# Output projection loop reordered across the tensor and vector engines; last expert block's down product done in plain fp32

A Trainium2 kernel in raw Bass, reviewed for correctness before it was run.

## The reference

~~~python
import math
import jax, jax.numpy as jnp
from jax import lax
import numpy as np
D_MODEL = 1024
BATCH = 1
SEQ = 1024
DEPTH = 1
ATTN_HEADS = 4
ATTN_QK_DIM = 64
ATTN_V_DIM = 2 * ATTN_QK_DIM
ATTN_WIDTH = ATTN_HEADS * ATTN_V_DIM
QK_COLS = ATTN_HEADS * ATTN_QK_DIM
Q_BLOCK = 128
CONV_WIDTH = D_MODEL // 4
CONV_KERNEL = 31
SSM_WIDTH = D_MODEL // 4
SSM_GROUP = 16
SSM_GROUPS = SSM_WIDTH // SSM_GROUP
SSM_STATE = 64
MIX_WIDTH = ATTN_WIDTH + CONV_WIDTH + SSM_WIDTH
IN_COLS = 4 * QK_COLS + ATTN_WIDTH + 2 * CONV_WIDTH + SSM_WIDTH
REL_BUCKETS = 32
REL_MAX_EXACT = REL_BUCKETS // 2
REL_MAX_DIST = 128
N_EXPERT_GROUPS = 4
EXPERTS_PER_GROUP = 8
N_EXPERTS = N_EXPERT_GROUPS * EXPERTS_PER_GROUP
TOP_K_IN_GROUP = 2
EXPERT_FF = D_MODEL // 2
MOE_BLOCK = 256
RMS_EPS = 1e-6
LN_EPS = 1e-5
kernel_name = "hymba_diffattn_conformer_s5_hmoe"
def rms_norm(x, g):
    xf = x.astype(jnp.float32)
    y = xf * lax.rsqrt(jnp.mean(xf * xf, axis=-1, keepdims=True) + RMS_EPS)
    return (y * g.astype(jnp.float32)).astype(x.dtype)
def layer_norm(x, g, b):
    xf = x.astype(jnp.float32)
    mu = jnp.mean(xf, axis=-1, keepdims=True)
    var = jnp.mean(jnp.square(xf - mu), axis=-1, keepdims=True)
    y = (xf - mu) * lax.rsqrt(var + LN_EPS)
    return (y * g.astype(jnp.float32) + b.astype(jnp.float32)).astype(x.dtype)
def rel_bucket(rel):
    n = jnp.maximum(rel, 0)
    nf = jnp.maximum(n, 1).astype(jnp.float32)
    large = REL_MAX_EXACT + (jnp.log(nf / REL_MAX_EXACT) / math.log(REL_MAX_DIST / REL_MAX_EXACT)
                             * (REL_BUCKETS - REL_MAX_EXACT)).astype(jnp.int32)
    large = jnp.minimum(large, REL_BUCKETS - 1)
    return jnp.where(n < REL_MAX_EXACT, n, large)
def diff_attention(q1, q2, k1, k2, v, lam, rel_table):
    B, L, H, dk = q1.shape
    n_blk = L // Q_BLOCK
    scale = dk ** -0.5
    kpos = jnp.arange(L)
    def block(i):
        start = i * Q_BLOCK
        q1b = lax.dynamic_slice_in_dim(q1, start, Q_BLOCK, axis=1)
        q2b = lax.dynamic_slice_in_dim(q2, start, Q_BLOCK, axis=1)
        rel = (start + jnp.arange(Q_BLOCK))[:, None] - kpos[None, :]
        bias = jnp.transpose(rel_table[rel_bucket(rel)], (2, 0, 1)).astype(jnp.float32)
        causal = rel >= 0
        def probs(qb, k):
            s = jnp.einsum('bqhd,bkhd->bhqk', qb, k).astype(jnp.float32) * scale + bias
            return jax.nn.softmax(jnp.where(causal, s, -1e30), axis=-1)
        p = probs(q1b, k1) - lam * probs(q2b, k2)
        return jnp.einsum('bhqk,bkhd->bqhd', p.astype(v.dtype), v)
    out = lax.map(block, jnp.arange(n_blk))
    return jnp.moveaxis(out, 0, 1).reshape(B, L, H, v.shape[-1])
def conformer_conv(u, conv_w, conv_b, ln_g, ln_b):
    a, gate = jnp.split(u, 2, axis=-1)
    h = a * jax.nn.sigmoid(gate)
    h = lax.conv_general_dilated(h, conv_w[:, None, :], window_strides=(1,),
                                 padding=[(CONV_KERNEL - 1, 0)],
                                 dimension_numbers=('NWC', 'WIO', 'NWC'),
                                 feature_group_count=CONV_WIDTH) + conv_b
    h = layer_norm(h, ln_g, ln_b)
    return jax.nn.silu(h)
def _ssm_combine(e1, e2):
    ar1, ai1, br1, bi1 = e1
    ar2, ai2, br2, bi2 = e2
    ar = ar2 * ar1 - ai2 * ai1
    ai = ar2 * ai1 + ai2 * ar1
    br = ar2 * br1 - ai2 * bi1 + br2
    bi = ar2 * bi1 + ai2 * br1 + bi2
    return (ar, ai, br, bi)
def s5_ssm(u, lam_re, lam_im, log_dt, b_re, b_im, c_re, c_im, d, glu_w, glu_b):
    f32 = jnp.float32
    Bsz, L, _ = u.shape
    uf = u.astype(f32).reshape(Bsz, L, SSM_GROUPS, SSM_GROUP)
    dt = jnp.exp(log_dt.astype(f32))[:, None]
    lr, li = lam_re.astype(f32), lam_im.astype(f32)
    mag = jnp.exp(lr * dt)
    ar, ai = mag * jnp.cos(li * dt), mag * jnp.sin(li * dt)
    den = lr * lr + li * li
    zr = ((ar - 1.0) * lr + ai * li) / den
    zi = (ai * lr - (ar - 1.0) * li) / den
    bre, bim = b_re.astype(f32), b_im.astype(f32)
    bbr = zr[..., None] * bre - zi[..., None] * bim
    bbi = zr[..., None] * bim + zi[..., None] * bre
    bu_re = jnp.einsum('blgh,gph->blgp', uf, bbr)
    bu_im = jnp.einsum('blgh,gph->blgp', uf, bbi)
    a_re = jnp.broadcast_to(ar, (1, L, SSM_GROUPS, SSM_STATE))
    a_im = jnp.broadcast_to(ai, (1, L, SSM_GROUPS, SSM_STATE))
    _, _, x_re, x_im = lax.associative_scan(_ssm_combine, (a_re, a_im, bu_re, bu_im), axis=1)
    y = (jnp.einsum('blgp,ghp->blgh', x_re, c_re.astype(f32))
         - jnp.einsum('blgp,ghp->blgh', x_im, c_im.astype(f32))
         + uf * d.astype(f32).reshape(SSM_GROUPS, SSM_GROUP))
    g = jax.nn.gelu(y.reshape(Bsz, L, SSM_WIDTH))
    out = g * jax.nn.sigmoid(g @ glu_w.astype(f32) + glu_b.astype(f32))
    return out.astype(u.dtype)
def hierarchical_moe(h, gw, gb, ew, eb, w_gate, w_up, w_down):
    f32 = jnp.float32
    T, D = h.shape
    g_logits = (h @ gw).astype(f32) + gb.astype(f32)
    g_prob = jax.nn.softmax(g_logits, axis=-1)
    g_idx = jnp.argmax(g_logits, axis=-1)
    g_p = jnp.take_along_axis(g_prob, g_idx[:, None], axis=1)
    e_logits = ((h @ ew).astype(f32) + eb.astype(f32)).reshape(T, N_EXPERT_GROUPS, EXPERTS_PER_GROUP)
    e_logits = jnp.take_along_axis(e_logits, g_idx[:, None, None], axis=1)[:, 0]
    top_v, top_i = lax.top_k(e_logits, TOP_K_IN_GROUP)
    gate = g_p * jax.nn.softmax(top_v, axis=-1)
    expert = g_idx[:, None].astype(jnp.int32) * EXPERTS_PER_GROUP + top_i.astype(jnp.int32)
    S = T * TOP_K_IN_GROUP
    flat_e = expert.reshape(S)
    flat_tok = jnp.repeat(jnp.arange(T, dtype=jnp.int32), TOP_K_IN_GROUP)
    flat_w = gate.reshape(S)
    order = jnp.argsort(flat_e)
    se, st, sw = flat_e[order], flat_tok[order], flat_w[order]
    counts = jnp.bincount(flat_e, length=N_EXPERTS)
    padded = (counts + MOE_BLOCK - 1) // MOE_BLOCK * MOE_BLOCK
    start = jnp.cumsum(counts) - counts
    pend = jnp.cumsum(padded)
    pstart = pend - padded
    dest = pstart[se] + jnp.arange(S) - start[se]
    n_blocks = -(-S // MOE_BLOCK) + N_EXPERTS
    P = n_blocks * MOE_BLOCK
    tok_pad = jnp.full((P,), T, jnp.int32).at[dest].set(st)
    w_pad = jnp.zeros((P,), f32).at[dest].set(sw)
    blk_e = jnp.minimum(jnp.searchsorted(pend, jnp.arange(n_blocks) * MOE_BLOCK, side='right'),
                        N_EXPERTS - 1)
    h_ext = jnp.concatenate([h, jnp.zeros((1, D), h.dtype)], axis=0)
    def expert_block(args):
        tok, e = args
        xb = h_ext[tok]
        act = jax.nn.silu(xb @ w_gate[e]) * (xb @ w_up[e])
        return act @ w_down[e]
    yb = lax.map(expert_block, (tok_pad.reshape(n_blocks, MOE_BLOCK), blk_e))
    yb = yb.reshape(P, D) * w_pad[:, None].astype(h.dtype)
    return jnp.zeros((T + 1, D), h.dtype).at[tok_pad].add(yb)[:T]
def setup_inputs(seed: int = 0) -> dict:
    key = jax.random.key(seed)
    ks = iter(jax.random.split(key, 48))
    f32 = jnp.float32
    def nrm(shape, scale):
        return scale * jax.random.normal(next(ks), shape, f32)
    G, P, H = SSM_GROUPS, SSM_STATE, SSM_GROUP
    n_idx = jnp.arange(P, dtype=f32)
    return {
        "x": nrm((BATCH, SEQ, D_MODEL), 1.0),
        "rel_bias": nrm((REL_BUCKETS, ATTN_HEADS), 0.1),
        "ln1_g": 1.0 + nrm((DEPTH, D_MODEL), 0.02),
        "w_in": nrm((DEPTH, D_MODEL, IN_COLS), D_MODEL ** -0.5),
        "lam_q1": nrm((DEPTH, ATTN_QK_DIM), 0.1),
        "lam_k1": nrm((DEPTH, ATTN_QK_DIM), 0.1),
        "lam_q2": nrm((DEPTH, ATTN_QK_DIM), 0.1),
        "lam_k2": nrm((DEPTH, ATTN_QK_DIM), 0.1),
        "subln_g": 1.0 + nrm((DEPTH, ATTN_V_DIM), 0.02),
        "conv_w": nrm((DEPTH, CONV_KERNEL, CONV_WIDTH), CONV_KERNEL ** -0.5),
        "conv_b": nrm((DEPTH, CONV_WIDTH), 0.02),
        "conv_ln_g": 1.0 + nrm((DEPTH, CONV_WIDTH), 0.02),
        "conv_ln_b": nrm((DEPTH, CONV_WIDTH), 0.02),
        "ssm_lam_re": -0.5 + nrm((DEPTH, G, P), 0.01),
        "ssm_lam_im": math.pi * n_idx + nrm((DEPTH, G, P), 0.01),
        "ssm_log_dt": jax.random.uniform(next(ks), (DEPTH, G), f32, math.log(1e-3), math.log(1e-1)),
        "ssm_b_re": nrm((DEPTH, G, P, H), (2 * H) ** -0.5),
        "ssm_b_im": nrm((DEPTH, G, P, H), (2 * H) ** -0.5),
        "ssm_c_re": nrm((DEPTH, G, H, P), P ** -0.5),
        "ssm_c_im": nrm((DEPTH, G, H, P), P ** -0.5),
        "ssm_d": nrm((DEPTH, SSM_WIDTH), 1.0),
        "ssm_glu_w": nrm((DEPTH, SSM_WIDTH, SSM_WIDTH), SSM_WIDTH ** -0.5),
        "ssm_glu_b": nrm((DEPTH, SSM_WIDTH), 0.02),
        "w_out": nrm((DEPTH, MIX_WIDTH, D_MODEL), MIX_WIDTH ** -0.5),
        "ln2_g": 1.0 + nrm((DEPTH, D_MODEL), 0.02),
        "group_router_w": nrm((DEPTH, D_MODEL, N_EXPERT_GROUPS), D_MODEL ** -0.5),
        "group_router_b": nrm((DEPTH, N_EXPERT_GROUPS), 0.01),
        "expert_router_w": nrm((DEPTH, D_MODEL, N_EXPERTS), D_MODEL ** -0.5),
        "expert_router_b": nrm((DEPTH, N_EXPERTS), 0.01),
        "w_gate": nrm((DEPTH, N_EXPERTS, D_MODEL, EXPERT_FF), D_MODEL ** -0.5),
        "w_up": nrm((DEPTH, N_EXPERTS, D_MODEL, EXPERT_FF), D_MODEL ** -0.5),
        "w_down": nrm((DEPTH, N_EXPERTS, EXPERT_FF, D_MODEL), EXPERT_FF ** -0.5),
        "final_g": 1.0 + nrm((D_MODEL,), 0.02),
    }
def reference(x, rel_bias, ln1_g, w_in, lam_q1, lam_k1, lam_q2, lam_k2, subln_g,
              conv_w, conv_b, conv_ln_g, conv_ln_b,
              ssm_lam_re, ssm_lam_im, ssm_log_dt, ssm_b_re, ssm_b_im, ssm_c_re, ssm_c_im,
              ssm_d, ssm_glu_w, ssm_glu_b, w_out, ln2_g,
              group_router_w, group_router_b, expert_router_w, expert_router_b,
              w_gate, w_up, w_down, final_g):
    B, L, D = x.shape
    splits = np.cumsum([QK_COLS, QK_COLS, QK_COLS, QK_COLS, ATTN_WIDTH, 2 * CONV_WIDTH]).tolist()
    for l in range(DEPTH):
        h = rms_norm(x, ln1_g[l])
        proj = h @ w_in[l]
        q1, q2, k1, k2, v, conv_in, ssm_in = jnp.split(proj, splits, axis=-1)
        q1, q2, k1, k2 = (t.reshape(B, L, ATTN_HEADS, ATTN_QK_DIM) for t in (q1, q2, k1, k2))
        v = v.reshape(B, L, ATTN_HEADS, ATTN_V_DIM)
        lam_init = 0.8 - 0.6 * math.exp(-0.3 * l)
        lam = (jnp.exp(jnp.sum(lam_q1[l].astype(jnp.float32) * lam_k1[l].astype(jnp.float32)))
               - jnp.exp(jnp.sum(lam_q2[l].astype(jnp.float32) * lam_k2[l].astype(jnp.float32)))
               + lam_init)
        a = diff_attention(q1, q2, k1, k2, v, lam, rel_bias)
        a = (rms_norm(a, subln_g[l]) * (1.0 - lam_init)).reshape(B, L, ATTN_WIDTH)
        c = conformer_conv(conv_in, conv_w[l], conv_b[l], conv_ln_g[l], conv_ln_b[l])
        s = s5_ssm(ssm_in, ssm_lam_re[l], ssm_lam_im[l], ssm_log_dt[l], ssm_b_re[l], ssm_b_im[l],
                   ssm_c_re[l], ssm_c_im[l], ssm_d[l], ssm_glu_w[l], ssm_glu_b[l])
        x = x + jnp.concatenate([a, c, s], axis=-1) @ w_out[l]
        h2 = rms_norm(x, ln2_g[l]).reshape(B * L, D)
        x = x + hierarchical_moe(h2, group_router_w[l], group_router_b[l], expert_router_w[l],
                                 expert_router_b[l], w_gate[l], w_up[l], w_down[l]).reshape(B, L, D)
    return rms_norm(x, final_g)
_drawn_inputs = setup_inputs
def setup_inputs(seed=0):
    import zlib
    import numpy as np
    out = dict(_drawn_inputs(seed))
    spreads = {}
    factors = {'subln_g': 9.376,
     'conv_b': 2.67,
     'conv_ln_g': 14.276,
     'conv_ln_b': 15.813,
     'ssm_lam_re': 200.0,
     'ssm_b_im': 88.424,
     'ssm_c_re': 101.4,
     'ssm_glu_b': 64.0,
     'group_router_b': 25.639,
     'expert_router_b': 19.473,
     'final_g': 20.889,
     'ssm_lam_im': 30.0,
     'ssm_log_dt': 35.192,
     'ssm_b_re': 64.0,
     'ssm_c_im': 64.0,
     'ln2_g': 4.487}
    for name, (base, spread) in spreads.items():
        noise = np.random.default_rng([zlib.crc32(name.encode()), seed]).standard_normal(out[name].shape)
        drawn = base * np.exp(spread * noise) if base else spread * noise
        out[name] = __import__('jax').numpy.asarray(drawn.astype(out[name].dtype))
    for name, factor in factors.items():
        out[name] = (out[name] * factor).astype(out[name].dtype)
    return out
~~~

## The kernel before

This version passed the check below.

Parts that the change does not touch are left out, as marked.

~~~python
import math
from contextlib import ExitStack
import numpy as np
import concourse.bass as bass
import concourse.mybir as mybir
from concourse.mybir import ActivationFunctionType as ACT
from concourse.mybir import AluOpType as ALU
from concourse.mybir import AxisListType as AX
F32 = mybir.dt.float32
BF16 = mybir.dt.bfloat16
F32R = mybir.dt.float32r
I32 = mybir.dt.int32
U32 = mybir.dt.uint32
P = 128
D = 1024
L = 1024
KD = D // P
NT = L // P
HEADS, DK, DV = 4, 64, 128
CH = 256
TAPS = 31
GROUPS, GCH, STATES = 16, 16, 64
PAIRS = GROUPS // 2
CHUNK = 8
NC = L // CHUNK
SCAN_STEPS = int(math.log2(NC))
COLS = 2304
WCH = 256
BUCKETS = 32
EXPERTS, EGROUPS, EPG, FF = 32, 4, 8, 512
FK = FF // P
NOVER = 2 * L // P
NB = EXPERTS + NOVER
NBLK = NB + 2
OOB = float(1 << 20)
RMS_EPS, LN_EPS = 1e-6, 1e-5
SCALE = DK ** -0.5
LAM_INIT = 0.8 - 0.6 * math.exp(0.0)
NEG = -1e30
TWO_PI = (6.28125, 0.0019350051879882812, 3.019915981956753e-07)
ROUND = 12582912.0
PI = 3.1415925
CHUNKS = [(1024, "v"), (2048, "ssm"), (1280, "v"), (1792, "gate"), (1536, "a"),
# ... lines 44 to 52 left out
UNITS = units()
LAST_UNIT = {c: max(n for n, u in enumerate(UNITS) if u[0] == c) for c in range(len(CHUNKS))}
MISC_AT = {}
# ... lines 56 to 61 left out
ITEMS = [(h, i) for h in range(HEADS) for i in range(NT)]
NI = len(ITEMS)
ITERS = NI + 2
MISC_AT[ITERS + 1] = [("head", 6), ("head", 7)]
MISC_ORDER = [j for n in sorted(MISC_AT) for j in MISC_AT[n]]
def build(nc, t):
    with ExitStack() as ctx:
        def sb(name, shape, dt=F32):
            return ctx.enter_context(nc.sbuf_tensor(name, shape, dt))
        def sem(name):
            return ctx.enter_context(nc.semaphore(name))
        x2_dram = nc.dram_tensor("x2_rows", [L, D], F32, kind="Internal").ap()
        band_rows = nc.dram_tensor("band_rows", [HEADS, P, 384], F32, kind="Internal").ap()
        toep_rows = nc.dram_tensor("toep_rows", [GROUPS, GCH, 2 * P], F32, kind="Internal").ap()
        h2_dram = nc.dram_tensor("h2_rows", [L, D], F32, kind="Internal").ap()
        y2_dram = nc.dram_tensor("y2_rows", [2 * L, D], F32, kind="Internal").ap()
        with nc.sbuf_tensor("RD", [P, 8192], F32) as RD, nc.sbuf_tensor("RF", [P, 8192], F32) as RF, \
                nc.sbuf_tensor("RG", [P, 8192], F32) as RG, nc.sbuf_tensor("band", [P, HEADS, 256], F32) as band, \
                nc.sbuf_tensor("xr", [P, 1024], F32) as xr:
# ... lines 81 to 88 left out
        RAB = sb("RAB", [P, 16384])
        RA = RAB[:, 0:8192]
        RB = RAB[:, 8192:16384]
        RCE = sb("RCE", [P, 8192])
        RE = RCE[:, 0:4096]
        RC = RCE[:, 4096:8192]
# ... lines 95 to 107 left out
        UT = RG[:, 2048:4096].rearrange("p (g c) -> p g c", g=GROUPS)
        XR = RG[:, 4096:5120].rearrange("p (a c) -> p a c", a=PAIRS)
        XI = RG[:, 5120:6144].rearrange("p (a c) -> p a c", a=PAIRS)
# ... lines 111 to 117 left out
        TG = RE[:, 2048:4096].rearrange("p (g n) -> p g n", g=GROUPS)
        CAR = RD[:, 0:1152].rearrange("p (a t h) -> p a t h", a=PAIRS, t=9)
        CAI = RD[:, 1152:2304].rearrange("p (a t h) -> p a t h", a=PAIRS, t=9)
        VBR = RD[:, 6144:7168].rearrange("p (a i h) -> p a i h", a=PAIRS, i=CHUNK)
        VBI = RD[:, 7168:8192].rearrange("p (a i h) -> p a i h", a=PAIRS, i=CHUNK)
# ... lines 123 to 131 left out
        BBR = scratch(128).rearrange("p (a h) -> p a h", a=PAIRS)
        BBI = scratch(128).rearrange("p (a h) -> p a h", a=PAIRS)
        PWR = scratch(72).rearrange("p (t a) -> p t a", a=PAIRS)
        PWI = scratch(72).rearrange("p (t a) -> p t a", a=PAIRS)
        RVR = scratch(64).rearrange("p (t a) -> p t a", a=PAIRS)
        RVI = scratch(64).rearrange("p (t a) -> p t a", a=PAIRS)
        sv = scratch(8 * 24).rearrange("p (n a) -> p n a", a=PAIRS)
        lrow = scratch(128)
        ctmp = scratch(256)
        lamv = RG[:, 6144:6400].rearrange("p (v n) -> p v n", v=4)
        onehot = RG[0:BUCKETS, 6400:6784]
        brow = RG[0:HEADS, 6784:7168]
        ksb = RG[:, 7168:8192].rearrange("p (q n) -> p q n", q=4)
        TMP4 = [RF[:, 6144:7168], RF[:, 7168:8192], RE[:, 2048:3072], RE[:, 3072:4096]]
        silu = RG[:, 0:2048].rearrange("p (i n) -> p i n", i=4)
        pexp = RE[:, :].rearrange("p (s n) -> p s n", s=4)
        xg = [RD[:, 0:1024], RD[:, 1024:2048]]
        xgT = RD[:, 2048:3072].rearrange("p (k n) -> p k n", k=KD)
        actb = RD[:, 4096:4608]
        actT_lo, actT_hi = act_parts[:, 0:512], act_parts[:, 512:1024]
        wg_hi, wg_lo = wg_parts[:, 0:4096], wg_parts[:, 4096:8192]
        wd_hi, wd_lo = wd_parts[:, 0:4096], wd_parts[:, 4096:8192]
        yb = [RD[:, 6144:7168], RD[:, 7168:8192]]
        wgate = [RA[:, 0:4096].rearrange("p (k n) -> p k n", k=KD), RB[:, 0:4096].rearrange("p (k n) -> p k n", k=KD)]
        wup = [RA[:, 4096:8192].rearrange("p (k n) -> p k n", k=KD), RB[:, 4096:8192].rearrange("p (k n) -> p k n", k=KD)]
        wdown = [RE[:, :].rearrange("p (k n) -> p k n", k=FK), RC[:, :].rearrange("p (k n) -> p k n", k=FK)]
        r0 = 0
        def route(n):
            nonlocal r0
            r0 += n
            assert r0 <= 8192
            return RD[:, r0 - n:r0]
        slot1h = route(2048).rearrange("p (r n) -> p r n", r=16)
        blk1h = route(16 * NBLK).rearrange("p (r n) -> p r n", r=16)
        bval = route(48 * NBLK).rearrange("p (r n v) -> p r n v", r=16, v=3)
        before0 = r0
        MM = route(512).rearrange("p (r n) -> p r n", r=16)
        MP = route(512).rearrange("p (r n) -> p r n", r=16)
        RK = route(256).rearrange("p (t n) -> p t n", t=NT)
# ... lines 171 to 205 left out
        PDR = sb("PDR", [P, SCAN_STEPS, PAIRS])
        PDI = sb("PDI", [P, SCAN_STEPS, PAIRS])
# ... lines 208 to 238 left out
        psum = ctx.enter_context(nc.psum_tensor("psum", [P, 8, 512], F32))
# ... lines 240 to 375 left out
        y2t = RF[:, :].rearrange("p (s r n) -> p s r n", s=4, r=2)
        def bc(ap, shape):
            return ap.to_broadcast(shape)
        def vec(name, **kw):
# ... lines 380 to 412 left out
        SET_N = len(set_loads)
        PAR_N = len(par_loads)
        block = ctx.enter_context(nc.Block())
        @block.sync
        def _(sp):
# ... lines 418 to 426 left out
            sp.wait_ge(band_row, 1)
            sp.dma_start(band_rows, bc(brow[:, :].unsqueeze(1), [HEADS, P, 384])).then_inc(band_dram, 16)
            sp.wait_ge(band_dram, 16)
            sp.dma_start(band[:, :, :], bass.AP(tensor=band_rows.tensor, offset=P - 1,
# ... lines 431 to 444 left out
            wo = t["w_out"][0].rearrange("(k p) n -> p k n", p=P)
            sp.dma_start(wout[:, 0:5], wo[:, 0:5]).then_inc(wout_in[0], 16)
            def load_gu(s, e):
                sp.dma_start(wgate[s], t["w_gate"][0, e].rearrange("(p k) n -> p k n", p=P)).then_inc(wgu_in[s], 16)
                sp.dma_start(wup[s], t["w_up"][0, e].rearrange("(p k) n -> p k n", p=P)).then_inc(wgu_in[s], 16)
            def load_d(s, e):
                sp.dma_start(wdown[s], t["w_down"][0, e].rearrange("(p k) n -> p k n", p=P)).then_inc(wd_in[s], 16)
            load_gu(0, 0)
            sp.wait_ge(conv_ok, 4)
            sp.wait_ge(silu_t, 4)
            sp.dma_start(wout[:, 6:8], wo[:, 6:8]).then_inc(wout_in[2], 16)
            sp.wait_ge(o_ps, NI)
            sp.dma_start(wout[:, 5:6], wo[:, 5:6]).then_inc(wout_in[1], 16)
            load_d(0, 0)
            load_gu(1, 1)
# ... lines 460 to 466 left out
            def reload_gu(s, e, left):
                gone = sp.snap(left * 4)
                sp.wait_ge(ex_u, left)
                sp.dma_start(wup[s], wu[bass.ds(e, 1)].rearrange("e p k n -> (e p) k n")).then_inc(wgu_in[s], 16)
                sp.wait_ge(ex_gl, gone)
                sp.dma_start(wgate[s], wg[bass.ds(e, 1)].rearrange("e p k n -> (e p) k n")).then_inc(wgu_in[s], 16)
            def reload_d(s, e, left):
                sp.wait_ge(ex_wl, left * FK)
                sp.dma_start(wdown[s], wd[bass.ds(e, 1)].rearrange("e p k n -> (e p) k n")).then_inc(wd_in[s], 16)
            def blocks_to(e):
                at = slice(e, e + 1) if isinstance(e, int) else bass.ds(e, 1)
# ... lines 478 to 490 left out
            nov = sp.value_load(nov_i[0:1, 0:1], min_val=0, max_val=NOVER)
            sp.wait_ge(ex_gl, sp.snap(nov * 4 + 4 * (EXPERTS + 1)))
            sp.dma_start(x2[:, :, :], x2_dram.rearrange("(i p) d -> p i d", p=P)).then_inc(x2_back, 16)
            sp.wait_ge(moe_done, 4)
# ... lines 495 to 500 left out
        def _(pool):
# ... lines 502 to 527 left out
            for h in range(HEADS):
                pool.affine_select(out=band[:, h, :], in_=band[:, h, :], compare_op=ALU.is_ge, fill=NEG / SCALE,
                                   base=P, pattern=[[-1, 256]], channel_multiplier=1).then_inc(band_ok, 1)
            pool.wait_ge(set_in, SET_N * 16)
            pool.wait_ge(uT_ps, 4)
            pool.tensor_tensor(uc, uc, bc(dbc.rearrange("p (g h) -> p g h", h=GCH).unsqueeze(2), [P, GROUPS, CHUNK, GCH]), ALU.mult).then_inc(ud_ok, 1)
            pool.wait_ge(vin_ev, 4)
            pool.wait_ge(toep_dram, 64)
# ... lines 536 to 557 left out
            for h in range(HEADS):
# ... lines 559 to 561 left out
                o = mixT[:, h, :].rearrange("p (i v) -> p i v", i=NT)
                pool.tensor_tensor(o, o, bc(hrstd[:, h, :].unsqueeze(2), [P, NT, DV]), ALU.mult).then_inc(head_o, 1)
            for i in range(NT):
                pool.wait_ge(ms2v_ok, i + 1)
# ... lines 566 to 588 left out
            def block_io(b):
# ... lines 590 to 593 left out
                if b:
                    pool.wait_ge(ex_y0, b)
                    pool.wait_ge(ex_y1, b)
                    scatter(tabi[:, 1, b - 1:b], (b - 1) % 2)
            pool.wait_ge(idx_ok, 1)
# ... lines 599 to 605 left out
            for b in range(EXPERTS, EXPERTS + NOVER, 2):
                with pool.If(nov > b - EXPERTS):
                    block_io(b)
                    block_io(b + 1)
            pool.tensor_copy(cur[:, 0:1], tabi[:, 1, bass.ds(nov + (EXPERTS - 1), 1)]).then_inc(cur_c, 1)
            pool.wait_ge(tail_y, 2)
            pool.wait_ge(cur_c, 1)
# ... lines 613 to 628 left out
        def _(act):
# ... lines 630 to 644 left out
            def evac(u):
# ... lines 646 to 648 left out
                if kind == "ssm":
                    act.activation(uc[:, :, i, :], src[:, 0:CH].rearrange("p (g h) -> p g h", h=GCH), ACT.Copy).then_inc(unit_ev, 1)
                elif kind == "v":
                    c0 = CHUNKS[UNITS[u][0]][0] - 1024
                    act.activation(vtok[:, i, c0:c0 + WCH], src[:, 0:WCH], ACT.Copy).then_inc(unit_ev, 1)
                elif kind == "gate":
                    act.activation(convo[:, i // 2, 512 * (i % 2):512 * (i % 2) + 512], src, ACT.Sigmoid).then_inc(unit_ev, 1)
                elif kind == "a":
                    act.activation(convh[:, i // 2, 512 * (i % 2):512 * (i % 2) + 512], src, ACT.Copy).then_inc(unit_ev, 1)
                else:
                    c = 2 * (UNITS[u][0] - 5) + i // 2
                    if u == LAST_UNIT[4] + 1:
                        act.wait_ge(xT_ps, NT)
                    act.activation(qkT[:, c, 512 * (i % 2):512 * (i % 2) + 512], src, ACT.Copy).then_inc(unit_ev, 1)
            for u in range(6):
                evac(u)
            act.wait_ge(band_ps, 1)
            act.activation(brow[:, :], psum[0:HEADS, 0, 0:384], ACT.Copy, scale=1.0 / SCALE).then_inc(band_row, 1)
            act.wait_ge(lam_dot, 1)
            act.activation(lam[:, 2:4], lam[:, 0:2], ACT.Exp).then_inc(lam_exp, 1)
# ... lines 669 to 679 left out
            for i in range(4):
                act.wait_ge(uT_ps, i + 1)
                act.activation(UT[:, 4 * i:4 * i + 4, :].rearrange("p g c -> p (g c)"), bank(i), ACT.Copy).then_inc(uT_ev, 1)
            for i in range(4):
                act.wait_ge(wi_ps, i + 1)
                dst = (WinR, WinI)[i // 2]
                act.activation(dst[:, 4 * (i % 2):4 * (i % 2) + 4, :].rearrange("p a s -> p (a s)"), bank(i), ACT.Copy).then_inc(wi_ev, 1)
            act.wait_ge(k_ps, 1)
            act.wait_ge(kz_ok, 1)
# ... lines 689 to 696 left out
            for i in range(4):
                act.wait_ge(vin_ps, i + 1)
                dst = (XR, XI)[i // 2]
                act.activation(dst[:, 4 * (i % 2):4 * (i % 2) + 4, 1:NC],
                               bank(i % 2).rearrange("p (a c) -> p a c", a=4)[:, :, 0:NC - 1], ACT.Copy).then_inc(vin_ev, 1)
            for u in range(LAST_UNIT[3] + 1, len(UNITS)):
                evac(u)
# ... lines 704 to 753 left out
            def p_evac(k):
                h, i = ITEMS[k]
                act.wait_ge(pT_ps, k + 1)
                act.activation(pT[k % 2][:, 0:i + 1, :].rearrange("p k n -> p (k n)"),
                               banks(4, 2)[:, 0:(i + 1) * P], ACT.Copy).then_inc(pT_ev, 1)
            def o_evac(k):
                h, i = ITEMS[k]
                act.wait_ge(o_ps, k + 1)
                o = mixT[:, h, i * P:(i + 1) * P]
                act.activation(o, psum[:, 6, 0:P], ACT.Copy).then_inc(o_ev, 1)
                act.activation(psum[:, 6, P:2 * P], psum[:, 6, 0:P], ACT.Square, accum_out=hss[:, h, i:i + 1]).then_inc(head_ss, 1)
            for k in range(ITERS + 2):
# ... lines 766 to 783 left out
            for i in range(NT):
# ... lines 785 to 791 left out
                act.dma_start(h2_dram[i * P:(i + 1) * P, :].rearrange("p (k n) -> p k n", k=KD),
                              mixT[:, :, i * P:(i + 1) * P]).then_inc(h2_out, 16)
            act.wait_ge(gd_ok, 1)
            act.activation(rrv("gexp"), rrv("gdif"), ACT.Exp)
            act.activation(rrv("eexp"), rrv("edif"), ACT.Exp).then_inc(ge_ok, 1)
            def actT_evac(done):
                act.wait_ge(ex_aT, done)
                act.activation(actT_hi, bank(4), ACT.Copy).then_inc(ex_aTe, 1)
            def split_high(b, down):
                at = slice(b, b + 1) if isinstance(b, int) else bass.ds(b, 1)
                slot = act.value_load(blkx[0:1, 0, at], min_val=0, max_val=1)
                loads = [act.value_load(blkx[0:1, 1 + n, at], min_val=1, max_val=EXPERTS // 2) for n in range(2)]
                base = act.snap(slot * (FK * D))
                for n in range(2):
                    act.wait_ge(wd_in[n], act.snap(loads[n] * 16))
                if down is not None:
                    act.wait_ge(ex_y, down)
                for k in range(FK):
                    act.activation(wd_hi[:, D * k:D * k + D], RCE[:, bass.ds(base + D * k, D)], ACT.Copy).then_inc(ex_wh, 1)
            def gate_high(b, used):
                at = slice(b, b + 1) if isinstance(b, int) else bass.ds(b, 1)
# ... lines 813 to 815 left out
                for n in range(2):
                    act.wait_ge(wgu_in[n], act.snap(loads[n] * 32))
                if used is not None:
                    act.wait_ge(ex_g, used)
                for q in range(4):
                    act.activation(wg_hi[:, D * q:D * q + D], RAB[:, bass.ds(base + D * q, D)], ACT.Copy).then_inc(ex_gh, 1)
            def rows_high(done):
                act.wait_ge(ex_xTe, done)
                act.activation(xT_hi[:, :], xgT.rearrange("p k n -> p (k n)"), ACT.Copy).then_inc(ex_xh, 1)
            def silu_gate(done):
                act.wait_ge(ex_g, done)
                act.activation(actb, bank(2), ACT.Silu).then_inc(ex_s, 1)
            def y_half(s, b, down, scat, done):
                gate = tabg[:, b:b + 1] if isinstance(b, int) else tabg[:, bass.ds(b, 1)]
                act.wait_ge(ex_y, down)
                if scat is not None:
                    act.wait_ge(scat_out[s], scat)
                act.activation(yb[s][:, 0:512], bank(5), ACT.Copy, scale=gate).then_inc(done, 1)
            def step(j, s):
                b, prev, b1, b2 = j * 2 + s, j * 2 + s - 1, j * 2 + s + 1, j * 2 + s + 2
# ... lines 836 to 849 left out
            gate_high(1, 1)
            rows_high(2)
            step(0, 1)
            step(1, 0)
            step(1, 1)
            with act.Fori(2, EXPERTS // 2) as j:
                for s in range(2):
                    step(j, s)
            nov = act.value_load(nov_i[0:1, 0:1], min_val=0, max_val=NOVER)
            for b in range(0, NOVER, 2):
                with act.If(nov > b):
                    for s in range(2):
                        step((EXPERTS + b) // 2, s)
            blocks, last = act.snap(nov + EXPERTS), act.snap(nov + (EXPERTS - 1))
            scat = act.snap(nov * 8 + 16 * (EXPERTS // 2 - 1))
            split_high(last, last)
            actT_evac(blocks)
            y_half(1, last, blocks, scat, tail_y)
            act.wait_ge(moe_done, 4)
            act.dma_start(fgb, t["final_g"].rearrange("(o d) -> o d", o=1).to_broadcast([P, D])).then_inc(fg_in, 16)
            for i in range(NT + 1):
                if i < NT:
                    act.wait_ge(y2_in[i % 4], 16 * (i // 4 + 1))
                    if i >= 3:
                        act.wait_ge(fin_ok, i - 2)
                    act.activation(banks(2 * (i % 3), 2), y2t[:, i % 4, 0, :], ACT.Copy).then_inc(ya_ps, 1)
                if i >= 1:
                    act.wait_ge(x3_ok, i)
                    if i >= 2:
                        act.wait_ge(ms3_ok, i - 1)
                    act.activation(banks(6, 2), banks(2 * ((i - 1) % 3), 2), ACT.Square,
                                   accum_out=ms3[:, i - 1:i]).then_inc(ms3_ok, 1)
        @block.tensor
        def _(pe):
# ... lines 884 to 920 left out
            pe.transpose(psum[:, 1, 128:256], crow[:, 0, :], ident[:, :])
            pe.transpose(psum[:, 1, 256:384], crow[:, 1, :], ident[:, :]).then_inc(lrow_ps, 1)
            for u in range(NT - 2, 16):
                unit(u)
# ... lines 925 to 1049 left out
                    scores(k, 0)
                if k < NI:
                    scores(k, 1)
                if 2 <= k < NI + 2:
                    times_v(k - 2)
                if 1 <= k <= NI:
                    turn(k - 1)
                for job in MISC_AT.get(k, []):
                    misc(job)
            for s in range(3):
                pe.wait_ge(wout_in[s], 16)
            pe.wait_ge(rw_in, 32)
            pe.wait_ge(misc_ev, sum(1 for j in MISC_ORDER if j[0] != "conv_to_ch"))
            pe.wait_ge(conv_ok, 4)
            pe.wait_ge(ssm_ok, 1)
            for k in range(NT + 2):
                if k < NT:
                    if k >= 2:
                        pe.wait_ge(x2_ok, k - 1)
                    for half in range(2):
                        for c in range(KD):
                            ins = pe.matmul(bank(2 * (k % 2) + half), mixT[:, c, k * P:(k + 1) * P],
                                            wout[:, c, 512 * half:512 * half + 512], start=c == 0, stop=c == KD - 1)
                    ins.then_inc(proj_ps, 1)
                if k >= 2:
                    pe.wait_ge(h2T_ok, k - 1)
                    if k >= 3:
                        pe.wait_ge(lg_ok, k - 2)
                    for c in range(KD):
                        ins = pe.matmul(psum[:, 4, 0:36], h2T[:, c, :], rw[:, c, :], start=c == 0, stop=c == KD - 1)
                    ins.then_inc(lg_ps, 1)
                if 1 <= k <= NT:
                    pe.wait_ge(h2_ok, k)
                    if k >= 2:
                        pe.wait_ge(lg_ok, k - 1)
                    for c in range(4):
                        pe.transpose(psum[:, 4, P * c:P * c + P], mixT[:, c, (k - 1) * P:k * P], ident[:, :])
                    for c in range(4):
                        ins = pe.transpose(psum[:, 5, P * c:P * c + P], mixT[:, 4 + c, (k - 1) * P:k * P], ident[:, :])
                    ins.then_inc(h2T_ps, 1)
            pe.wait_ge(mm_ok, 1)
            pe.wait_ge(const_ok, 3)
            pe.matmul(bank(0)[:, 0:256], tri[:, :], mbf[:, :, :].rearrange("p t n -> p (t n)"), start=True, stop=False)
            for s in range(1, NT):
                pe.matmul(bank(0)[:, 32 * s:256], onesb[:, :], mbf[:, 0:NT - s, :].rearrange("p t n -> p (t n)"),
                          start=False, stop=s == NT - 1)
            for i in range(NT):
                ins = pe.matmul(bank(1)[:, 0:32], onesb[:, :], mbf[:, i, :], start=i == 0, stop=i == NT - 1)
            ins.then_inc(rank_ps, 1)
            pe.wait_ge(tab_ok, 1)
            for r in range(16):
                ins = pe.matmul(bank(2)[:, 0:3 * NBLK], slot1h[:, r, :], bval[:, r].rearrange("p n v -> p (n v)"),
                                start=r == 0, stop=r == 15)
            ins.then_inc(tab_ps, 1)
            def xT(s, got):
                pe.wait_ge(gather_in[s], got)
# ... lines 1106 to 1108 left out
                ins.then_inc(ex_xT, 1)
            def block_weights(b):
                at = slice(b, b + 1) if isinstance(b, int) else bass.ds(b, 1)
                slot = pe.value_load(blkx[0:1, 0, at], min_val=0, max_val=1)
                return slot, [pe.value_load(blkx[0:1, 1 + n, at], min_val=1, max_val=EXPERTS // 2) for n in range(2)]
            def up_product(base):
                for k in range(KD):
                    ins = pe.matmul(bank(3), xgT[:, k, :], RAB[:, bass.ds(base + FF * k, FF)], start=k == 0, stop=k == KD - 1)
# ... lines 1117 to 1125 left out
            def aT(a, freed):
# ... lines 1127 to 1129 left out
                for k in range(FK):
                    ins = pe.transpose(psum[:, 4, P * k:P * k + P],
                                       actb.rearrange("p (n k) -> p k n", k=FK)[:, k, :], ident[:, :])
                ins.then_inc(ex_aT, 1)
            def down(b1, freed):
                pe.wait_ge(ex_aTe, b1)
                pe.wait_ge(ex_aTl, b1)
                pe.wait_ge(ex_wl, b1 * FK if isinstance(b1, int) else pe.snap(b1 * FK))
                if freed is not None:
                    pe.wait_ge(ex_y0, freed)
                    pe.wait_ge(ex_y1, freed)
                for half in range(2):
                    for k in range(FK):
# ... lines 1143 to 1146 left out
                        ins = pe.matmul(bank(5 + half), lo, wd_hi[:, cols], start=False, stop=k == FK - 1)
                ins.then_inc(ex_y, 1)
            def step(j, s):
                first = isinstance(j, int) and j == 0 and s == 0
# ... lines 1151 to 1157 left out
                for n in range(2):
                    pe.wait_ge(wgu_in[n], pe.snap(loads[n] * 32))
                pe.wait_ge(ex_xTe, b1)
                if not first:
# ... lines 1162 to 1170 left out
                if not first:
                    down(b, freed)
            pe.wait_ge(idx_ok, 1)
            xT(0, 16)
            step(0, 0)
            step(0, 1)
            with pe.Fori(1, EXPERTS // 2) as j:
                for s in range(2):
                    step(j, s)
            nov = pe.value_load(nov_i[0:1, 0:1], min_val=0, max_val=NOVER)
            for b in range(0, NOVER, 2):
                with pe.If(nov > b):
                    for s in range(2):
                        step((EXPERTS + b) // 2, s)
            blocks, last = pe.snap(nov + EXPERTS), pe.snap(nov + (EXPERTS - 1))
            aT(blocks, last)
            down(blocks, last)
        @block.vector
        def _(dve):
            n = [0]
            def link(ins):
                n[0] += 1
                ins.then_inc(dve_c, 1)
                dve.wait_ge(dve_c, n[0])
            def norm_pair(r):
                dve.wait_ge(ms_ok, 2 * r + 2)
                dve.tensor_scalar(msv[:, 2 * r:2 * r + 2], ms[:, 2 * r:2 * r + 2], 1.0 / D, RMS_EPS, ALU.mult, ALU.add)\
                   .then_inc(msv_ok, 1)
                dve.wait_ge(rstd_ok, r + 1)
                for i in (2 * r, 2 * r + 1):
                    dve.tensor_scalar(xt[:, i, :], xt[:, i, :], rstd[:, i:i + 1], None, ALU.mult).then_inc(xn_ok, 1)
            def hT_evac(i):
# ... lines 1203 to 1205 left out
                for b in range(2):
                    dve.tensor_tensor(hT[:, 4 * b:4 * b + 4, i * P:(i + 1) * P],
                                      bank(2 * (i % 2) + b).rearrange("p (k n) -> p k n", k=4),
                                      bc(g1[:, 4 * b:4 * b + 4].unsqueeze(2), [P, 4, P]), ALU.mult).then_inc(hT_ok, 1)
            norm_pair(0)
            for r in range(1, 4):
# ... lines 1212 to 1312 left out
            for half in range(2):
                dve.wait_ge(y_ps, half + 1)
                for r in range(2):
                    src = bank(2 * r + half).rearrange("p (g j h) -> p j g h", g=4, j=CHUNK)
# ... lines 1317 to 1320 left out
            def stats(k, m):
# ... lines 1322 to 1326 left out
                S = banks(2 * m, 2)
# ... lines 1328 to 1355 left out
            for k in range(ITERS + 2):
# ... lines 1357 to 1378 left out
                    c, half = i // 2, i % 2
                    dve.wait_ge(silu_t, i + 1)
                    link(dve.tensor_scalar(silu[:, i, :], silu[:, i, :], 0.5, 0.5, ALU.mult, ALU.add))
                    z = convo[:, c, 512 * half:512 * half + 512]
                    dve.tensor_tensor(z, z, silu[:, i, :], ALU.mult).then_inc(conv_ok, 1)
                if k == 19:
                    dve.wait_ge(misc_ev, 4 + 4 + 2 + 4)
                    gl = RG[:, 2048:4096]
                    link(dve.tensor_scalar(gl, gl, 0.5, 0.5, ALU.mult, ALU.add))
                    dve.tensor_tensor(RD[:, 6144:8192], RG[:, 4096:6144], gl, ALU.mult).then_inc(ssm_ok, 1)
                if k >= 10 and (k - 10) % NT == 0:
                    h = (k - 10) // NT
                    dve.wait_ge(head_ss, (h + 1) * NT)
                    dve.tensor_scalar(hssv[:, h, :], hss[:, h, :], 1.0 / DV, RMS_EPS, ALU.mult, ALU.add).then_inc(head_var, 1)
            for k in range(NT + 2):
                if k < NT:
                    dve.wait_ge(proj_ps, k + 1)
                    dve.wait_ge(xr_in, 16 * (k + 1))
                    if k == 0:
                        dve.wait_ge(ssm_ok, 1)
                    dve.tensor_tensor(x2[:, k, :], banks(2 * (k % 2), 2), xr[:, :], ALU.add).then_inc(x2_ok, 1)
                    dve.wait_ge(ms2_ok, k + 1)
                    dve.tensor_scalar(ms2v[:, k:k + 1], ms2[:, k:k + 1], 1.0 / D, RMS_EPS, ALU.mult, ALU.add).then_inc(ms2v_ok, 1)
                    dve.wait_ge(rstd2_ok, k + 1)
                    dve.tensor_scalar(mixT[:, :, k * P:(k + 1) * P], x2[:, k, :].rearrange("p (c n) -> p c n", c=KD),
                                      rstd2[:, k:k + 1], None, ALU.mult).then_inc(h2_ok, 1)
                if k >= 2:
                    dve.wait_ge(lg_ps, k - 1)
                    dve.tensor_tensor(logit[:, k - 2, :], psum[:, 4, 0:36], rbias[:, :], ALU.add).then_inc(lg_ok, 1)
                if 1 <= k <= NT:
                    dve.wait_ge(h2T_ps, k)
                    for b in range(2):
                        ins = dve.tensor_tensor(h2T[:, 4 * b:4 * b + 4, :], bank(4 + b).rearrange("p (k n) -> p k n", k=4),
                                                bc(g2k[:, 4 * b:4 * b + 4].unsqueeze(2), [P, 4, P]), ALU.mult)
                    ins.then_inc(h2T_ok, 1)
            dve.wait_ge(lg_ok, NT)
            dve.wait_ge(h2_out, 16 * NT)
            dve.wait_ge(const_ok, 4)
            T8 = [P, NT, 8]
            g8, mx8, e8, me8 = (rrv(x, 64).rearrange("p (t n) -> p t n", t=NT) for x in ("g8", "mx8", "e8", "me8"))
            gi8 = rrv("gi8", 64).bitcast(U32).rearrange("p (t n) -> p t n", t=NT)
            ei8 = rrv("ei8", 64).bitcast(U32).rearrange("p (t n) -> p t n", t=NT)
            gix = rrv("gix", 8)
            goh = rrv("goh", 32).rearrange("p (t n) -> p t n", t=NT)
            gsum, den, gp = rrv("gsum", 8), rrv("den", 8), rrv("gp", 8)
            gexp = rrv("gexp", 32).rearrange("p (t n) -> p t n", t=NT)
            gdif = rrv("gdif", 32).rearrange("p (t n) -> p t n", t=NT)
            edif, eexp = rrv("edif", 8), rrv("eexp", 8)
            gate = rrv("gate", 16).rearrange("p (r t) -> p r t", r=2)
            idx = rrv("idx", 16).rearrange("p (r t) -> p r t", r=2)
# ... lines 1429 to 1448 left out
            for i in range(NT):
                dve.max_index(ei8[:, i, :], me8[:, i, :], e8[:, i, :])
            dve.tensor_tensor(edif.unsqueeze(2), me8[:, :, 1:2], me8[:, :, 0:1], ALU.subtract).then_inc(gd_ok, 1)
            link(dve.memset(dst, 0.0))
            for r in range(2):
# ... lines 1454 to 1526 left out
            def gate_low(b):
# ... lines 1528 to 1530 left out
                for q in range(2):
                    dve.wait_ge(ex_gh, 4 * b + q + 1 if isinstance(b, int) else dve.snap(b * 4 + (q + 1)))
                    dve.tensor_tensor(wg_lo[:, D * q:D * q + D], RAB[:, bass.ds(base + D * q, D)], wg_hi[:, D * q:D * q + D],
                                      ALU.subtract).then_inc(ex_gl, 1)
            def split_low(b, b1):
                at = slice(b, b + 1) if isinstance(b, int) else bass.ds(b, 1)
                slot = dve.value_load(blkx[0:1, 0, at], min_val=0, max_val=1)
                base = dve.snap(slot * (FK * D))
                first = isinstance(b, int) and b == 0
                for k in range(FK):
                    dve.wait_ge(ex_wh, k + 1 if first else (b * FK + k + 1 if isinstance(b, int) else dve.snap(b * FK + (k + 1))))
                    dve.tensor_tensor(wd_lo[:, D * k:D * k + D], RCE[:, bass.ds(base + D * k, D)], wd_hi[:, D * k:D * k + D],
                                      ALU.subtract).then_inc(ex_wl, 1)
                dve.wait_ge(ex_aTe, b1)
                dve.tensor_tensor(actT_lo, bank(4), actT_hi, ALU.subtract).then_inc(ex_aTl, 1)
            def y_half(s, b, down, scat, done):
                g = tabg[:, b:b + 1] if isinstance(b, int) else tabg[:, bass.ds(b, 1)]
                dve.wait_ge(ex_y, down)
                if scat is not None:
                    dve.wait_ge(scat_out[s], scat)
# ... lines 1551 to 1565 left out
            xT_evac(1)
            gate_low(0)
            for j in range(2):
                for s in range(2):
                    step(j, s)
            with dve.Fori(2, EXPERTS // 2) as j:
                for s in range(2):
                    step(j, s)
            nov = dve.value_load(nov_i[0:1, 0:1], min_val=0, max_val=NOVER)
            for b in range(0, NOVER, 2):
                with dve.If(nov > b):
                    for s in range(2):
                        step((EXPERTS + b) // 2, s)
            blocks, last = dve.snap(nov + EXPERTS), dve.snap(nov + (EXPERTS - 1))
            scat = dve.snap(nov * 8 + 16 * (EXPERTS // 2 - 1))
            split_low(last, blocks)
            y_half(1, last, blocks, scat, tail_y)
            dve.wait_ge(x2_back, 16)
            for i in range(NT + 1):
                if i < NT:
                    x3 = banks(2 * (i % 3), 2)
                    dve.wait_ge(ya_ps, i + 1)
                    dve.tensor_tensor(x3, x3, y2t[:, i % 4, 1, :], ALU.add).then_inc(fin_c, 1)
                    dve.wait_ge(fin_c, i + 1)
                    dve.tensor_tensor(x3, x3, x2[:, i, :], ALU.add).then_inc(x3_ok, 1)
                if i >= 1:
                    if i == 1:
                        dve.wait_ge(fg_in, 16)
                    dve.wait_ge(ms3_ok, i)
                    dve.tensor_scalar(ms3v[:, i - 1:i], ms3[:, i - 1:i], 1.0 / D, RMS_EPS, ALU.mult, ALU.add).then_inc(ms3v_ok, 1)
                    dve.wait_ge(rstd3_ok, i)
                    dve.scalar_tensor_tensor(x2[:, i - 1, :], banks(2 * ((i - 1) % 3), 2), rstd3[:, i - 1:i], fgb,
                                             ALU.mult, ALU.mult).then_inc(fin_ok, 1)
_INS = ["x", "rel_bias", "ln1_g", "w_in", "lam_q1", "lam_k1", "lam_q2", "lam_k2", "subln_g", "conv_w", "conv_b",
# ... lines 1600 to 1611 left out
def kernel(**inputs):
# ... lines 1613 to 1619 left out
    for key, a in arrays.items():
        t[key[3:]] = nc.dram_tensor(key, a.shape, mybir.dt.from_np(a.dtype), kind="ExternalInput").ap()
    t["out"] = nc.dram_tensor("out", (1, L, D), F32, kind="ExternalOutput").ap()
# ... lines 1623 to 1626 left out
~~~

## The change

In the output projection, each row tile's second half-product moves behind the transposes of the previous tile and the logits of the tile before that, and the vector engine evacuates logits and transposes before it takes up the next projection. The tensor engine then has matmul work to do while the normalisation chain runs. In the MoE tail, the last block's down product no longer waits for its weights and activations to be split into high and low parts. It multiplies fp32 activations, copied once into `actT_last`, straight against the fp32 weights in `RCE`, which removes the splits from the critical path.

~~~diff
--- before.py
+++ after.py
@@ -148,8 +148,9 @@
         xg = [RD[:, 0:1024], RD[:, 1024:2048]]
         xgT = RD[:, 2048:3072].rearrange("p (k n) -> p k n", k=KD)
         actb = RD[:, 4096:4608]
         actT_lo, actT_hi = act_parts[:, 0:512], act_parts[:, 512:1024]
+        actT_last = RD[:, 6144 - 1024:6144 - 512]
         wg_hi, wg_lo = wg_parts[:, 0:4096], wg_parts[:, 4096:8192]
         wd_hi, wd_lo = wd_parts[:, 0:4096], wd_parts[:, 4096:8192]
         yb = [RD[:, 6144:7168], RD[:, 7168:8192]]
         wgate = [RA[:, 0:4096].rearrange("p (k n) -> p k n", k=KD), RB[:, 0:4096].rearrange("p (k n) -> p k n", k=KD)]
@@ -861,10 +862,10 @@
                     for s in range(2):
                         step((EXPERTS + b) // 2, s)
             blocks, last = act.snap(nov + EXPERTS), act.snap(nov + (EXPERTS - 1))
             scat = act.snap(nov * 8 + 16 * (EXPERTS // 2 - 1))
-            split_high(last, last)
-            actT_evac(blocks)
+            act.wait_ge(ex_aT, blocks)
+            act.activation(actT_last, bank(4), ACT.Copy).then_inc(ex_aTe, 1)
             y_half(1, last, blocks, scat, tail_y)
             act.wait_ge(moe_done, 4)
             act.dma_start(fgb, t["final_g"].rearrange("(o d) -> o d", o=1).to_broadcast([P, D])).then_inc(fg_in, 16)
             for i in range(NT + 1):
@@ -1061,17 +1062,18 @@
             pe.wait_ge(rw_in, 32)
             pe.wait_ge(misc_ev, sum(1 for j in MISC_ORDER if j[0] != "conv_to_ch"))
             pe.wait_ge(conv_ok, 4)
             pe.wait_ge(ssm_ok, 1)
+            def half_product(k, half):
+                for c in range(KD):
+                    ins = pe.matmul(bank(2 * (k % 2) + half), mixT[:, c, k * P:(k + 1) * P],
+                                    wout[:, c, 512 * half:512 * half + 512], start=c == 0, stop=c == KD - 1)
+                return ins
             for k in range(NT + 2):
                 if k < NT:
                     if k >= 2:
                         pe.wait_ge(x2_ok, k - 1)
-                    for half in range(2):
-                        for c in range(KD):
-                            ins = pe.matmul(bank(2 * (k % 2) + half), mixT[:, c, k * P:(k + 1) * P],
-                                            wout[:, c, 512 * half:512 * half + 512], start=c == 0, stop=c == KD - 1)
-                    ins.then_inc(proj_ps, 1)
+                    half_product(k, 0)
                 if k >= 2:
                     pe.wait_ge(h2T_ok, k - 1)
                     if k >= 3:
                         pe.wait_ge(lg_ok, k - 2)
@@ -1079,15 +1081,17 @@
                         ins = pe.matmul(psum[:, 4, 0:36], h2T[:, c, :], rw[:, c, :], start=c == 0, stop=c == KD - 1)
                     ins.then_inc(lg_ps, 1)
                 if 1 <= k <= NT:
                     pe.wait_ge(h2_ok, k)
+                    for c in range(4):
+                        pe.transpose(psum[:, 5, P * c:P * c + P], mixT[:, 4 + c, (k - 1) * P:k * P], ident[:, :])
                     if k >= 2:
                         pe.wait_ge(lg_ok, k - 1)
                     for c in range(4):
-                        pe.transpose(psum[:, 4, P * c:P * c + P], mixT[:, c, (k - 1) * P:k * P], ident[:, :])
-                    for c in range(4):
-                        ins = pe.transpose(psum[:, 5, P * c:P * c + P], mixT[:, 4 + c, (k - 1) * P:k * P], ident[:, :])
+                        ins = pe.transpose(psum[:, 4, P * c:P * c + P], mixT[:, c, (k - 1) * P:k * P], ident[:, :])
                     ins.then_inc(h2T_ps, 1)
+                if k < NT:
+                    half_product(k, 1).then_inc(proj_ps, 1)
             pe.wait_ge(mm_ok, 1)
             pe.wait_ge(const_ok, 3)
             pe.matmul(bank(0)[:, 0:256], tri[:, :], mbf[:, :, :].rearrange("p t n -> p (t n)"), start=True, stop=False)
             for s in range(1, NT):
@@ -1182,10 +1186,21 @@
                 with pe.If(nov > b):
                     for s in range(2):
                         step((EXPERTS + b) // 2, s)
             blocks, last = pe.snap(nov + EXPERTS), pe.snap(nov + (EXPERTS - 1))
+            slot, loads = block_weights(last)
+            base = pe.snap(slot * (FK * D))
             aT(blocks, last)
-            down(blocks, last)
+            for n in range(2):
+                pe.wait_ge(wd_in[n], pe.snap(loads[n] * 16))
+            pe.wait_ge(ex_aTe, blocks)
+            pe.wait_ge(ex_y0, last)
+            pe.wait_ge(ex_y1, last)
+            for half in range(2):
+                for k in range(FK):
+                    ins = pe.matmul(bank(5 + half), actT_last[:, P * k:P * k + P],
+                                    RCE[:, bass.ds(base + (D * k + 512 * half), 512)], start=k == 0, stop=k == FK - 1)
+            ins.then_inc(ex_y, 1)
         @block.vector
         def _(dve):
             n = [0]
             def link(ins):
@@ -1390,8 +1405,17 @@
                     h = (k - 10) // NT
                     dve.wait_ge(head_ss, (h + 1) * NT)
                     dve.tensor_scalar(hssv[:, h, :], hss[:, h, :], 1.0 / DV, RMS_EPS, ALU.mult, ALU.add).then_inc(head_var, 1)
             for k in range(NT + 2):
+                if k >= 2:
+                    dve.wait_ge(lg_ps, k - 1)
+                    dve.tensor_tensor(logit[:, k - 2, :], psum[:, 4, 0:36], rbias[:, :], ALU.add).then_inc(lg_ok, 1)
+                if 1 <= k <= NT:
+                    dve.wait_ge(h2T_ps, k)
+                    for b in range(2):
+                        ins = dve.tensor_tensor(h2T[:, 4 * b:4 * b + 4, :], bank(4 + b).rearrange("p (k n) -> p k n", k=4),
+                                                bc(g2k[:, 4 * b:4 * b + 4].unsqueeze(2), [P, 4, P]), ALU.mult)
+                    ins.then_inc(h2T_ok, 1)
                 if k < NT:
                     dve.wait_ge(proj_ps, k + 1)
                     dve.wait_ge(xr_in, 16 * (k + 1))
                     if k == 0:
@@ -1401,17 +1425,8 @@
                     dve.tensor_scalar(ms2v[:, k:k + 1], ms2[:, k:k + 1], 1.0 / D, RMS_EPS, ALU.mult, ALU.add).then_inc(ms2v_ok, 1)
                     dve.wait_ge(rstd2_ok, k + 1)
                     dve.tensor_scalar(mixT[:, :, k * P:(k + 1) * P], x2[:, k, :].rearrange("p (c n) -> p c n", c=KD),
                                       rstd2[:, k:k + 1], None, ALU.mult).then_inc(h2_ok, 1)
-                if k >= 2:
-                    dve.wait_ge(lg_ps, k - 1)
-                    dve.tensor_tensor(logit[:, k - 2, :], psum[:, 4, 0:36], rbias[:, :], ALU.add).then_inc(lg_ok, 1)
-                if 1 <= k <= NT:
-                    dve.wait_ge(h2T_ps, k)
-                    for b in range(2):
-                        ins = dve.tensor_tensor(h2T[:, 4 * b:4 * b + 4, :], bank(4 + b).rearrange("p (k n) -> p k n", k=4),
-                                                bc(g2k[:, 4 * b:4 * b + 4].unsqueeze(2), [P, 4, P]), ALU.mult)
-                    ins.then_inc(h2T_ok, 1)
             dve.wait_ge(lg_ok, NT)
             dve.wait_ge(h2_out, 16 * NT)
             dve.wait_ge(const_ok, 4)
             T8 = [P, NT, 8]
@@ -1577,9 +1592,8 @@
                     for s in range(2):
                         step((EXPERTS + b) // 2, s)
             blocks, last = dve.snap(nov + EXPERTS), dve.snap(nov + (EXPERTS - 1))
             scat = dve.snap(nov * 8 + 16 * (EXPERTS // 2 - 1))
-            split_low(last, blocks)
             y_half(1, last, blocks, scat, tail_y)
             dve.wait_ge(x2_back, 16)
             for i in range(NT + 1):
                 if i < NT:
~~~

## The check

The check is the build for the chip, then a run in the instruction-level simulator with its race detector on. The run must end, and the outputs must be finite and agree with the reference within bounds. The ways it can end:

A. it passes
B. a data race: two accesses to the same memory (SBUF, PSUM or DRAM) that nothing orders, a PSUM bank conflict among them
C. a semaphore race: a wait that different increments can meet, or an increment or clear that is not ordered with a wait and can change what the wait sees
D. deadlock or hang: instructions wait on each other for ever, whether the build finds the cycle, the simulator stops, or the run times out
E. NaN or inf turns up in an output or on the way
F. wrong values: finite, but they differ from the reference by more than the check allows
G. a read of memory that was never written or still holds another tile's data, or an access out of bounds
H. the build refuses the kernel: no space, an operand or instruction that the hardware rules do not allow, or a check of the builder such as low-precision accumulation
I. the chip stops the program with an error

## The review, before the run

**Projection loop, counts.**
- PE trip k now does half 0, logits (`lg_ps` reaches k-1), transposes (`h2T_ps` reaches k), then half 1 (`proj_ps` reaches k+1).
- DVE trip k waits `lg_ps` k-1, then `h2T_ps` k, then `proj_ps` k+1, which is the same order.
- k=0: only the projection runs, giving `h2_ok`=1.
- k=1: PE waits `h2_ok` 1, transposes, finishes half 1. DVE evacuates, then projects, giving `h2_ok`=2.
- k=2: PE needs `x2_ok` 1, `h2T_ok` 1 and `h2_ok` 2, all from DVE trips 0 and 1. Its `lg_ok` 1 comes from the head of DVE trip 2, which needs only `lg_ps` 1, already sent.
- k=8 and k=9 have no projection. `lg_ps` and `lg_ok` end at 8 and `h2T_ok` at 8, matching `dve.wait_ge(lg_ok, NT)`. No cycle.

**Banks 4 and 5.** Bank 5 is now transposed before `lg_ok`. Its last reader is the b=1 evacuation, which carries `h2T_ok`, and PE has passed `pe.wait_ge(h2T_ok, k - 1)` in the same trip. Bank 4 keeps `pe.wait_ge(lg_ok, k - 1)` between the logits read and the transposes. While DVE reads logits, PE writes only bank 5. While DVE evacuates 4 and 5, PE is in banks 0 to 3.

**Banks 0 to 3.** Trip k reuses banks 2(k%2) and 2(k%2)+1 after `x2_ok` k-1, which covers both halves of k-2. Each half is a complete start/stop group in its own bank, so the interleaved logits and transposes disturb no open group.

**mixT and h2T.** DVE overwrites columns k only after `proj_ps` k+1, which sits on half 1, last in PE order. `h2T` is rewritten after `h2T_ps` k, which follows the logits matmul that read it.

**Tail, actT_last.** `RD[:, 5120:5632]` appears to be the fp32 view of `actT_hi`; the declaration of `act_parts` is not shown. If so, the older accesses are ACT's own copy, which raises `ex_aTe`, DVE's subtract, which raises `ex_aTl`, and the reads in `down(last)`. `down` waits `ex_aTe` and `ex_aTl`, and PE then issues `aT(blocks, last)` in order. ACT writes after `act.wait_ge(ex_aT, blocks)`, so all are closed. PE reads after `ex_aTe` >= blocks. The range avoids `xgT`, `actb` and `yb`.

**Tail, RCE.** PE reads weights that only ACT and DVE read before. It now waits `wd_in[n]` at `loads[n] * 16` for both slots, the same test `split_high` used. The largest column is 4096 + 3072 + 512 + 512 = 8192, in bounds. The last reload, expert 31, goes in before this block. `x2_back` lands in `x2`, which the `ssm_ok` wait before its first write places in `RG`. `fgb` and `y2t` follow `moe_done`, hence `tail_y` and `ex_y`.

**Missing increments.** `ex_wl` now stops at 4·last, and `ex_wh` and `ex_aTl` also lose the last block. The visible waiters are `split_low`, `down` and `reload_d`. The highest `left` is the block count up to expert 29, below last, so no wait is starved. `ex_y0` and `ex_y1` >= last come from the last step, as before. `tail_y` still gets two increments.

**Layout and dtype.** `actb` is transposed by `"p (n k) -> p k n"`, and the weights use row p·4+k, so chunk k matches `RCE` at base + 1024k. Both operands are fp32 with a register offset on the moving one, as in `up_product`. Accuracy improves.

**Build.** `half_product` returns its last instruction. `block_weights(last)` takes the symbolic path already used in the loop.

Least trust: the hidden aliasing of `act_parts`, `x2` and the SP reload loop, which rest on inference from sizes and waits.

A 88%, B 4%, C 1%, D 3%, E 0.5%, F 1.5%, G 0.5%, H 1%, I 0.5%
Forecast: A

## The result

The version passed the check.

## Which parts matter

Each of these was run through the same check:

- the change without its part at lines 1186 to 1394 (from `aT(blocks, last)`) of the kernel before: deadlocked ("DeadlockException: Deadlock detected! / simulate(): machine quiescent with 48 timeline(s) still parked — deadlock: /   core 0 I-112: parked on SemWait { wait: SyncWait { sync_type: semaphore, id: 187, ant_name: Some("x2_ok"), wait_mode: sem_ge_imm, wait_value: Some(3), wait_reg: None }, receive_overhead_ns: 0 }")
- the change without its part at lines 1405 to 1581 (from `if k >= 2:`) of the kernel before: failed with a data race ("PsumBankConflict: PSUM bank conflict (core 0): DVE READ(psum) and the earlier PE WRITE(psum) both use PSUM bank 4, partitions 0-31, and nothing orders them: the earlier instruction is PE instruction #1122 and engine DVE is only synchronized with PE instructions through #1108. Two engines may not access one 2048-byte PSUM bank within the same 32-partition quadrant at the same time, reads included and whether or not their bytes overlap (here partitions 0-127 on PE and 0-127 on DVE): the bank is one single-ported RAM per partition and the hardware does not ")

## Why

**Projection loop: the new PE order needs the new DVE order.** In PE trip k the order is now `half_product(k, 0)`, `pe.wait_ge(h2T_ok, k - 1)`, logits, transposes with `pe.wait_ge(lg_ok, k - 1)` before bank 4, and last `half_product(k, 1).then_inc(proj_ps, 1)`. In DVE trip k the `lg_ps` wait and the `h2T_ps` wait come first, and `dve.wait_ge(proj_ps, k + 1)` follows. Both engines therefore go through logits, transposes and projection in the same order.

At k=2, PE needs `h2T_ok` 1 from DVE trip 1 and `lg_ok` 1 from the head of DVE trip 2. Neither depends on `proj_ps` 3. If DVE had kept its old order, `lg_ok` 1 would come after its wait for `proj_ps` 3. PE's half 1 stands behind its wait for `lg_ok` 1, so the two would block each other (not run in exactly this form).

**The run without the part from `aT(blocks, last)`.** It lacks the new DVE evacuation, while another part still deletes the old one, so nothing increments `h2T_ok` or `lg_ok`.
- In PE trip 2, `pe.wait_ge(h2T_ok, k - 1)` stands before half 1. It waits for 1 for ever, and `proj_ps` stays at 2.
- DVE trip 2 then waits for `proj_ps` 3, so `x2_ok` stays at 2.
- The reported waiter for `x2_ok` 3 fits this. It cannot be PE, whose own wait for 3 is at k=4, so it must sit in lines left out.
- That run also kept the old PE tail. Its `down(blocks, last)` waits on increments that the deleted `split_low` gave. The stop came earlier, so it says nothing about the tail.

**Bank 4: each evacuation must happen once, before PE is released.** DVE reads banks 4 and 5, then raises `h2T_ok`. PE's next write to bank 4, the logits, waits for that. The logits read raises `lg_ok`, which guards the bank 4 transposes.

The run without the part from `if k >= 2:` keeps the old evacuations as well. The first copy has already released PE. The second copy's waits are already met, so it reads bank 4 while PE may write it. The simulator reported exactly such a pair: a DVE read and a PE write on bank 4 that nothing orders. The message alone does not say which of the duplicate reads it was.

**Bank 5.** Its transposes moved ahead of the `lg_ok` wait. From k=2 on, `pe.wait_ge(h2T_ok, k - 1)` has passed and covers the last reader. Logits live in bank 4 only. Moving the bank 4 transposes ahead of `lg_ok` too would have raced with the logits read (not run).

**mixT and banks 0 to 3.** `proj_ps` sits on half 1, the last PE work of the trip. DVE overwrites tile k of `mixT` and reads both banks only after it. An increment on half 0 would have released DVE while half 1 was still due (not run).

**MoE tail.** `actT_last` is written after `act.wait_ge(ex_aT, blocks)`. That stands behind the previous `down` in PE order and its `ex_aTl` wait. PE reads it after `pe.wait_ge(ex_aTe, blocks)`. The weights are guarded by `pe.wait_ge(wd_in[n], pe.snap(loads[n] * 16))`, and banks 5 and 6 by `ex_y0` and `ex_y1` at `last`. Omitting the `wd_in` waits would have removed this block's own visible wait for its weights, since `split_high` no longer runs for it (not run).

**Not settled.** No run isolates the tail. Its safety rests on the pass and on reading, with the declaration of `act_parts`, the start of `aT` and the SP reload loop left out above.

## On a chip

The pass gives no chip time, so it leaves open whether the moved half-product really fills the wait or the plain fp32 product is faster than the split one; nothing shown measures either. If an ordering on bank 4 or 5 were missing and accesses of two engines met in one bank and quadrant at the same time on a chip, the Trainium skill's PSUM page says the hardware raises `PSUM_COLLISION`, colliding reads mostly return wrong data and colliding writes are mostly dropped unless they met only a read; the pass found no such pair.

## The review in hindsight

The forecast was right. The deciding step was the count at k=2, that "`lg_ok` 1 comes from the head of DVE trip 2, which needs only `lg_ps` 1, already sent". That is the point where the new PE order depends on the new DVE order. The deadlock run does not test that point: there no DVE evacuation was left at all, and by the code PE stops earlier, at its `h2T_ok` wait. Its bank 4 and 5 argument names the waits whose bypass by a second evacuation produced the bank conflict.

Two places are thinner than they read. The bank 5 argument rests on `pe.wait_ge(h2T_ok, k - 1)`, which is under `if k >= 2:`. At k=1 the first transposes are held in this loop only by `pe.wait_ge(h2_ok, k)` and earlier program order, as in the version before; the review did not say so.

"Accuracy improves" was stated without the dtypes of the split parts, which are left out above. The pass shows agreement within bounds, not a smaller error. The review did flag its inferences about `act_parts`, `x2` and the reload loop as such.

## What to carry to other kernels

When work is reordered inside one engine's loop, write the order of every semaphore for both engines in one trip and check that the partner takes them in the same order, trip by trip from the first, since some waits are not yet active in the early trips. When a block is moved, check that it runs exactly once. Without it a counter was never raised and the simulator stopped in a deadlock; with two copies, the first released the bank that the second still read. When a stage is dropped for the last item, carry over the waits it made on behalf of later readers and look for waiters on the counters it no longer raises.
